# Two-layer trunk: gated linear recurrence, differential attention, convolutional gated MLP, final norm

A Trainium2 kernel in Tile, and a series of changes to it. Each change is traced through the code, then its result is given.

The kernel streams the weights in `w` as units of 16 blocks through `raw` (3 slots). ScalarE rounds each half unit to a float32r tile in `hi`, VectorE puts the remainder in `lo`, and TensorE consumes both in the order of `stream`, through `next_blocks` once `first_stage` is done. Most other work (convolution, recurrence, attention, norms, gating) is a step queued by `defer` for a given block count and issued by `run_due` between matmuls, so `state["blk"]` fixes where these steps stand in the program order of each engine. Temporaries share small rotating pools, such as `t2` with 8 slots and `ps_t` with 2 PSUM slots, and a tile takes its slot at its first write. Semaphores are generated from tile accesses; what the author controls is the issue order, the slot counts and the match between `stream` and its consumers.

## The inputs

The reference program's inputs, by name, type and shape:

~~~text
x: float32 [1, 256, 2048]
positions: int32 [1, 256]
attn_norm: float32 [2, 2048]
w_in: float32 [2, 2048, 5120]
lambda_q1: float32 [2, 64]
lambda_k1: float32 [2, 64]
lambda_q2: float32 [2, 64]
lambda_k2: float32 [2, 64]
subln: float32 [2, 128]
lru_conv_w: float32 [2, 4, 1024]
lru_conv_b: float32 [2, 1024]
gate_a_w: float32 [2, 8, 128, 128]
gate_a_b: float32 [2, 8, 128]
gate_x_w: float32 [2, 8, 128, 128]
gate_x_b: float32 [2, 8, 128]
lru_lambda: float32 [2, 1024]
lru_norm: float32 [2, 1024]
w_out: float32 [2, 2048, 2048]
mlp_norm: float32 [2, 2048]
w_up: float32 [2, 2048, 12288]
ffn_conv_w: float32 [2, 3, 12288]
ffn_conv_b: float32 [2, 12288]
w_down: float32 [2, 6144, 2048]
final_norm: float32 [2048]
~~~

## The kernel

This version passes the check below. Parts that the changes do not touch are left out, as marked.

~~~python
import math
from contextlib import ExitStack
import concourse.bass as bass
import concourse.tile as tile
from concourse import mybir
from concourse._compat import with_exitstack
F32 = mybir.dt.float32
F32R = mybir.dt.float32r
I32 = mybir.dt.int32
AF = mybir.ActivationFunctionType
ALU = mybir.AluOpType
AX = mybir.AxisListType
P = 128
D_MODEL = 2048
SEQ = 256
DEPTH = 2
HEADS = 8
QK_DIM = 64
V_DIM = 128
LRU = 1024
LT = LRU // P
D_FF = 6144
EPS = 1e-6
KD = D_MODEL // P
NPAIR = KD // 2
NPH = D_FF // P // 2
UB = 16
U_IN = 40
U_OUT = 16
U_UP = 96
U_DN = 48
U_LAYER = U_IN + U_OUT + U_UP + U_DN
C_LCW, C_LCB, C_GB, C_LAM, C_LN, C_LRU = 0, 32, 40, 56, 64, 72
C_AN, C_MN, C_SUB, C_FCW, C_FCB, C_LAYER = 72, 88, 104, 105, 393, 489
C_FN = DEPTH * C_LAYER
C_ALL = C_FN + 16
K_ID, K_MASK, K_INVF, K_SIGN, K_ALL = 0, 128, 256, 257, 258
LAM_INIT = [0.8 - 0.6 * math.exp(-0.3 * l) for l in range(DEPTH)]
TWO_PI = 2.0 * math.pi
# ... lines 40 to 42 left out
MAGIC = 12582912.0
TURNS = 4096.0
SB = 8
RUN = 16
HI_SHARE = 0.65
FIRST = 4
FINE = 2
LEAD = 4
FULL = (0, 1)
HI_LEAD = 5
LO_LEAD = 4
RAW_BUFS = 3
HI_BUFS = 7
LO_BUFS = 6
@with_exitstack
def trunk_kernel(ctx: ExitStack, tc: tile.TileContext, w, x, gains, pos, cst, kc, lamv, gw, out):
    nc = tc.nc
    pe, act, dve, pool, sync = nc.tensor, nc.scalar, nc.vector, nc.gpsimd, nc.sync
    const = ctx.enter_context(tc.tile_pool(name="const", bufs=1))
    rawp = ctx.enter_context(tc.tile_pool(name="raw", bufs=RAW_BUFS))
    hip = ctx.enter_context(tc.tile_pool(name="hi", bufs=HI_BUFS))
    lop = ctx.enter_context(tc.tile_pool(name="lo", bufs=LO_BUFS))
    xhp = ctx.enter_context(tc.tile_pool(name="xh", bufs=KD))
    actp = ctx.enter_context(tc.tile_pool(name="actp", bufs=24))
    t2 = ctx.enter_context(tc.tile_pool(name="t2", bufs=8))
    t1 = ctx.enter_context(tc.tile_pool(name="t1", bufs=3))
    rp = ctx.enter_context(tc.tile_pool(name="rp", bufs=1))
    sm = ctx.enter_context(tc.tile_pool(name="sm", bufs=16))
    ps_main = ctx.enter_context(tc.tile_pool(name="ps_main", bufs=2, space=bass.MemoryType.PSUM))
    ps_sc = ctx.enter_context(tc.tile_pool(name="ps_sc", bufs=1, space=bass.MemoryType.PSUM))
    ps_t = ctx.enter_context(tc.tile_pool(name="ps_t", bufs=2, space=bass.MemoryType.PSUM))
    def tmp2(name):
        return t2.tile([P, 2, SEQ + 3], F32, tag="t2", name=name)[:, :, 0:SEQ]
    def tmp1(name, n=SEQ):
        return t1.tile([P, SEQ], F32, tag="t1", name=name)[:, 0:n]
    def small(name, n):
        return sm.tile([P, 16], F32, tag="sm", name=name)[:, 0:n]
    gain_sb = const.tile([P, 2 * KD], F32, name="gain_sb")
    cst_sb = const.tile([P, C_ALL], F32, name="cst_sb")
    kc_sb = const.tile([P, K_ALL], F32, name="kc_sb")
    lam_sb = t2.tile([P, 2, SEQ + 3], F32, tag="t2", name="lam_sb").rearrange("p a b -> p (a b)")[
        :, 0:DEPTH * 4 * QK_DIM
    ]
    pos_sb = t1.tile([P, SEQ], I32, tag="t1", name="pos_sb")
    x_sb = [const.tile([P, 2, SEQ], F32, name=f"x{i}") for i in range(NPAIR)]
    trig_sb = const.tile([P, 2, SEQ], F32, name="trig_sb")
    ones = const.tile([P, 1], F32, name="ones")
    mones = const.tile([P, 1], F32, name="mones")
    mhalf = const.tile([P, 2], F32, name="mhalf")
    half_sb = const.tile([P, 1], F32, name="half_sb")
    hb_sb = const.tile([P, DEPTH, 2 * LT], F32, name="hb_sb")
    sp2_sb = const.tile([P, DEPTH, LT], F32, name="sp2_sb")
    decay_sb = const.tile([P, DEPTH, LT], F32, name="decay_sb")
    gsub_sb = const.tile([P, DEPTH], F32, name="gsub_sb")
    nlam_sb = const.tile([P, DEPTH], F32, name="nlam_sb")
    ident = kc_sb[:, K_ID:K_ID + P]
    def ccol(l, c, n=1):
        at = l * C_LRU + c if c < C_LRU else (DEPTH - 1) * C_LRU + l * (C_LAYER - C_LRU) + c
        return cst_sb[:, at:at + n]
    raw_t, hi_t, lo_t = {}, {}, {}
    half_unit = UB * P // 2
    PROJECTED = [(0, i) for i in range(NPAIR) if i not in FULL]
# ... lines 105 to 107 left out
    PROJECTED += rest
    stream = []
    for l in range(DEPTH):
        b = l * U_LAYER
        if l == 0:
            for i in range(KD // 2):
                quarter, part = divmod(i, 2)
                cols = slice(part * half_unit, (part + 1) * half_unit)
                stream.append([(b + quarter, cols), (b + 16 + quarter, cols)])
            order = [4, 5, 20, *range(6, 16), 21, 22, 23]
        else:
            order = [*range(0, 8)]
            for quarter in range(4):
                order += [16 + quarter, 8 + 2 * quarter, 9 + 2 * quarter]
            order += [20, 21, 22, 23]
        order += [*range(24, U_IN)]
        for half, i in PROJECTED:
            order += [U_IN + 8 * h + i for h in ((0, 1) if half is None else (half,))]
        order += [*range(U_IN + U_OUT, U_LAYER)]
        stream += [[(b + i, slice(0, UB * P))] for i in order]
    n_units = len(stream)
    state = {"load": 0, "hi": 0, "lo": 0, "blk": 0, "at": 0, "seq": 0, "side": 0, "hold": False}
    def new_raw(v):
        raw_t[v] = rawp.tile([P, UB * P], F32, tag="raw", name=f"raw{v}")
        return raw_t[v]
    def load_to(u):
        while state["load"] <= min(u, n_units - 1):
            v = state["load"]
            raw, at = new_raw(v), 0
            for unit, cols in stream[v]:
                n = cols.stop - cols.start
                sync.dma_start(out=raw[:, at:at + n], in_=w[unit, :, cols])
                at += n
            state["load"] += 1
    n_split = n_units * UB // SB
    def raw_part(v):
        ru, part = divmod(v, UB // SB)
        return raw_t[ru][:, part * SB * P:(part + 1) * SB * P]
    def hi_to(u):
        while state["hi"] <= min(u, n_split - 1):
            v = state["hi"]
            hi_t[v] = hip.tile([P, SB * P], F32R, tag="hi", name=f"hi{v}")
            act.activation(out=hi_t[v], in_=raw_part(v), func=AF.Copy)
            state["hi"] += 1
    def lo_to(u):
        while state["lo"] <= min(u, n_split - 1):
            v = state["lo"]
            lo_t[v] = lop.tile([P, SB * P], F32R, tag="lo", name=f"lo{v}")
            dve.tensor_tensor(out=lo_t[v], in0=raw_part(v), in1=hi_t[v].bitcast(F32), op=ALU.subtract)
            if (v + 1) % (UB // SB) == 0:
                raw_t.pop(v // (UB // SB))
            state["lo"] += 1
    deferred = []
    def defer(n, fn):
        state["seq"] += 1
        deferred.append((state["blk"] + n, state["seq"], fn))
    def steps(*pairs):
        for n, fn in pairs:
            defer(n, fn)
    def run_due(everything=False):
        while True:
            due = [d for d in deferred if everything or d[0] <= state["blk"]]
            if not due:
                return
# ... lines 172 to 174 left out
    def passed(blocks):
        state["blk"] += blocks
    def next_blocks(n, timed=True):
        b = state["at"]
        u, s = divmod(b, SB)
        if s == 0:
            hi_t.pop(u - 1, None)
            lo_t.pop(u - 1, None)
            lo_to(u)
        if state["hold"]:
            pass
        elif s == 0:
            hi_to(u + HI_LEAD)
        elif s == SB // 2:
            lo_to(u + LO_LEAD)
            load_to(state["lo"] // (UB // SB) + RAW_BUFS - 1)
        state["at"] += n
        if timed:
            run_due()
            passed(n)
        return hi_t[u][:, s * P:(s + n) * P], lo_t[u][:, s * P:(s + n) * P]
    def narrow_group(dst, table, keys):
        last = len(keys) - 1
        for i, key in enumerate(keys):
            wh, wl = next_blocks(1)
            o = table[key]
            pe.matmul(out=dst, lhsT=wh, rhs=o[:, 0], start=(i == 0), stop=False)
            pe.matmul(out=dst, lhsT=wh, rhs=o[:, 1], start=False, stop=False)
            pe.matmul(out=dst, lhsT=wl, rhs=o[:, 0], start=False, stop=(i == last))
    def wide_items(bank, table, keys, first=True, last=True):
        end = len(keys) - 1
        return [(bank, table, key, first and i == 0, last and i == end) for i, key in enumerate(keys)]
    def runs(items):
        for i in range(0, len(items), RUN):
            run(items[i:i + RUN])
    def run(items):
        sides = (0, 1) if state["side"] == 0 else (1, 0)
        state["side"] = sides[1]
        taken = []
        for side in sides:
            for i, (dst, table, key, first, last) in enumerate(items):
                if side == sides[0]:
                    taken.append(next_blocks(1, timed=False))
                run_due()
                if side == 0:
                    o = table[key].rearrange("p a b -> p (a b)")
                else:
# ... lines 222 to 227 left out
    def evacuate(pb, dst, wait=0):
        def second_halves():
            act.activation(out=dst, in_=pb[:, :, SEQ:], func=AF.Copy)
        def first_halves():
            dve.tensor_tensor(out=dst, in0=pb[:, :, 0:SEQ], in1=dst, op=ALU.add)
        steps((wait + 1, second_halves), (wait + 4, first_halves))
    def banks(name):
        return ps_main.tile([P, 2, 512], F32, tag="main", name=name)
    def tbank(name, n=512):
        return ps_t.tile([P, 512], F32, tag="t", name=name)[:, 0:n]
    xh = {}
    def split_high(pool_, tag, name, src, scale):
        t = pool_.tile([P, 2, SEQ], F32R, tag=tag, name=name)
        act.activation(out=t[:, 0], in_=src, func=AF.Copy, scale=scale)
        return t
    def split_low(t, src, scale):
        dve.scalar_tensor_tensor(
            out=t[:, 1], in0=src, scalar=scale, in1=t[:, 0].bitcast(F32), op0=ALU.mult, op1=ALU.subtract
        )
    class Sums:
        def __init__(self, name, width):
            self.name, self.width, self.n = name, width, 0
        def add(self, sq):
            if self.n == 0:
                self.acc = rp.tile([P, 2, SEQ], F32, tag="acc", name=f"acc_{self.name}", bufs=1)
                self.kept = sq
            elif self.n == 1:
                dve.tensor_tensor(out=self.acc, in0=self.kept, in1=sq, op=ALU.add)
                self.kept = None
            else:
                dve.tensor_tensor(out=self.acc, in0=self.acc, in1=sq, op=ALU.add)
            self.n += 1
        def fold(self):
            dve.tensor_tensor(out=self.acc[:, 0], in0=self.acc[:, 0], in1=self.acc[:, 1], op=ALU.add)
        def total(self):
            ps = tbank(f"ss_{self.name}", 2)
            for tb in range(2):
# ... lines 265 to 268 left out
        def column(self, sums):
# ... lines 270 to 274 left out
            self.col = rp.tile([P, 2], F32, tag=f"col_{self.name[0]}", name=f"col_{self.name}", bufs=2)
# ... lines 276 to 284 left out
        def to_row(self):
            pb = self.spread()
            self.row = rp.tile([P, SEQ], F32, tag=f"row_{self.name[0]}", name=f"row_{self.name}", bufs=1)
            act.activation(out=self.row, in_=pb, func=AF.Copy)
        def finish(self, start):
            steps((start, self.fold), (start + 8, self.total), (start + 17, self.to_row))
        def row2(self):
            return self.row.unsqueeze(1).to_broadcast([P, 2, SEQ])
    def setup_tables():
        n, f = tmp2("turns"), tmp2("rest")
        ang, many = tmp1("ang"), tmp1("many")
        def twice(t):
            return t.unsqueeze(1).to_broadcast([P, 2, SEQ])
        def angle():
            dve.tensor_copy(out=many, in_=pos_sb)
            dve.tensor_scalar(out=ang, in0=many, scalar1=kc_sb[:, K_INVF:K_INVF + 1], scalar2=None, op0=ALU.mult)
# ... lines 301 to 317 left out
        def reduced():
# ... lines 319 to 323 left out
            )
        def mirrored(side):
            pool.tensor_scalar(out=n, in0=f, scalar1=-1.0, scalar2=side * math.pi, op0=ALU.mult, op1=ALU.add)
        def folded(side):
            dve.tensor_tensor(out=f, in0=f, in1=n, op=ALU.min if side > 0 else ALU.max)
        def sines():
            act.activation(out=trig_sb, in_=f, func=AF.Sin)
        def signed():
            dve.tensor_scalar(
                out=trig_sb[:, 1], in0=trig_sb[:, 1], scalar1=kc_sb[:, K_SIGN:K_SIGN + 1], scalar2=None, op0=ALU.mult
            )
# ... lines 335 to 337 left out
        )
    def setup_decay():
        def both(c, n):
            return cst_sb[:, 0:DEPTH * C_LRU].rearrange("p (l c) -> p l c", l=DEPTH)[:, :, c:c + n]
        def vec(name):
            return small(name, DEPTH * LT).rearrange("p (l c) -> p l c", l=DEPTH)
        lam = both(C_LAM, LT)
        e, z, z2, q = (vec(name) for name in ("e", "z", "z2", "q"))
        def exps():
            act.activation(out=e, in_=lam, func=AF.Abs)
            act.activation(out=e, in_=e, func=AF.Exp, scale=-1.0)
# ... lines 349 to 365 left out
        steps((0, exps), (6, argument), (12, lambda: terms(8, 4)), (16, lambda: terms(4, 0)), (20, close))
    def setup_lambda():
        s = small("s", 2 * DEPTH)
        pairs = lam_sb.rearrange("p (m t b) -> p m t b", t=2, b=QK_DIM)
        def dots():
            pr = tmp2("pr")[:, 0].rearrange("p (m b) -> p m b", b=QK_DIM)
            dve.tensor_tensor(out=pr, in0=pairs[:, :, 0], in1=pairs[:, :, 1], op=ALU.mult)
            dve.reduce_sum(out=s, in_=pr, axis=AX.X)
        def exps():
            act.activation(out=s, in_=s, func=AF.Exp)
        def close():
            for l in range(DEPTH):
# ... lines 378 to 385 left out
                )
        steps((0, dots), (8, exps), (16, close))
    mixed = {}
    pair = {}
    def lru_front(l, j):
        i = j % 2
        if i == 0:
            pair.clear()
            for name in ("gl", "th", "bx"):
                pair[name] = actp.tile([P, 2, SEQ], F32, tag="a", name=f"{name}{l}_{j}")
            pair["xc"] = tmp2(f"xc{l}_{j}")
        both = dict(pair)
        xc, gl = both["xc"][:, i], both["gl"][:, i]
        xg = t2.tile([P, 2, SEQ + 3], F32, tag="t2", name=f"xg{l}_{j}")
        xs, body = xg[:, 0], xg[:, :, 3:]
        cw = ccol(l, C_LCW + 4 * j, 4)
        pool.memset(xs[:, 0:3], 0.0)
        def scaled():
            dve.tensor_tensor(out=body, in0=body, in1=norms["n"].row2(), op=ALU.mult)
        def first_tap():
            act.activation(out=xc, in_=xs[:, 0:SEQ], func=AF.Identity, scale=cw[:, 0:1], bias=ccol(l, C_LCB + j))
            act.activation(out=gl, in_=body[:, 1], func=AF.Gelu_apprx_tanh)
        def taps():
            for t in range(1, 4):
                dve.scalar_tensor_tensor(
                    out=xc, in0=xs[:, t:t + SEQ], scalar=cw[:, t:t + 1], in1=xc, op0=ALU.mult, op1=ALU.add
                )
        def start(n=0):
            steps((n + 6, scaled), (n + 9, first_tap), (n + 13, taps))
            if i:
                lru_back(l, j - 1, both, n + (25 if l else 27))
        return body, start
    def lru_back(l, j0, both, n):
        gl, th, bx, xc = (both[name] for name in ("gl", "th", "bx", "xc"))
        y = bx
        tl = {}
        def gates():
            tl["gp"] = [tbank(f"gp{l}_{j0 + i}") for i in range(2)]
            for i in range(2):
                for g in range(2):
                    pe.matmul(
                        out=tl["gp"][i][:, g * SEQ:(g + 1) * SEQ], lhsT=gate_w[g * LT + j0 + i], rhs=xc[:, i],
                        start=True, stop=True,
                    )
            if j0 == LT - 2:
                gate_w.clear()
        def tanhs(i):
            j, gp, tr = j0 + i, tl["gp"][i], th[:, i]
            if i == 0:
                tl["ti"], tl["u"] = tmp2(f"ti{l}_{j0}"), tmp2(f"u{l}_{j0}")
            sp, rate = sp2_sb[:, l, j:j + 1], decay_sb[:, l, j:j + 1]
            act.activation(out=tr, in_=gp[:, 0:SEQ], func=AF.Tanh, scale=0.5, bias=hb_sb[:, l, j:j + 1])
            act.activation(
                out=tl["ti"][:, i], in_=gp[:, SEQ:], func=AF.Tanh, scale=0.5, bias=hb_sb[:, l, LT + j:LT + j + 1]
            )
            act.activation(out=tl["u"][:, i], in_=tr, func=AF.Exp, scale=rate, bias=rate)
            act.activation(out=tr, in_=tr, func=AF.Tanh, scale=sp, bias=sp)
        def guess():
            act.activation(out=tl["u"], in_=tl["u"], func=AF.Identity, scale=0.5, bias=half_sb)
        def gated():
            dve.scalar_tensor_tensor(out=bx, in0=tl["ti"], scalar=1.0, in1=xc, op0=ALU.add, op1=ALU.mult)
        def invert():
            t, u = tl["ti"], tl["u"]
            dve.scalar_tensor_tensor(out=t, in0=th, scalar=1.0, in1=u, op0=ALU.add, op1=ALU.mult)
            dve.scalar_tensor_tensor(out=u, in0=t, scalar=2.0, in1=u, op0=ALU.subtract, op1=ALU.mult)
        def root():
            tl["sq"] = tmp2(f"sq{l}_{j0}")
            act.activation(out=tl["sq"], in_=th, func=AF.Sqrt)
        def decay():
            act.activation(out=th, in_=tl["u"], func=AF.Identity, scale=-2.0, bias=mones)
        def force():
            sq = tl["sq"]
            dve.scalar_tensor_tensor(out=sq, in0=sq, scalar=-1.0, in1=tl["u"], op0=ALU.mult, op1=ALU.mult)
            dve.tensor_tensor(out=bx, in0=sq, in1=bx, op=ALU.mult)
# ... lines 460 to 463 left out
                )
        def gate():
            dve.tensor_tensor(out=y, in0=tl["sq"], in1=gl, op=ALU.mult)
            lru_y[j0] = y
        def square():
            act.activation(out=gl, in_=y, func=AF.Square)
        def summed():
            lru_sums[l].add(gl)
            if j0 == LT - 2:
                lru_sums[l].finish(18)
                for p in range(0, LT, 2):
                    lru_split(l, p, 44 + 20 * p)
        steps(
            (n, gates), (n + 4, lambda: tanhs(0)), (n + 8, lambda: tanhs(1)), (n + 11, guess), (n + 12, root),
            (n + 19, gated), (n + 20, invert), (n + 24, decay), (n + 26, force), (n + 31, scans), (n + 34, gate),
            (n + 40, square), (n + 46, summed),
        )
    lru_y = {}
    def lru_split(l, j0, start):
        parts = {}
        def scaled():
            y = lru_y[j0]
            dve.tensor_tensor(out=y, in0=y, in1=lru_sums[l].row2(), op=ALU.mult)
        def high():
            for i in range(2):
                parts[i] = split_high(actp, "a", f"ml{l}_{j0 + i}", lru_y[j0][:, i], ccol(l, C_LN + j0 + i))
        def low():
            y = lru_y.pop(j0)
            for i in range(2):
                split_low(parts[i], y[:, i], ccol(l, C_LN + j0 + i))
                mixed[HEADS + j0 + i] = parts[i]
        steps((start, scaled), (start + 3, high), (start + 7, low))
    lru_sums = {}
    SEG = ((0, P), (P, 3 * P))
    vals = {}
    def attention(l, h, tabs):
        qk = tmp2(f"qk{l}_{h}")
        rot = tmp2(f"rot{l}_{h}")
        cr, sr = (tabs[:, i].unsqueeze(1).to_broadcast([P, 2, SEQ]) for i in range(2))
        mx = small(f"mx{l}_{h}", 4).rearrange("p (q c) -> p q c", q=2)
        tot = small(f"tot{l}_{h}", 4).rearrange("p (q c) -> p q c", q=2)
# ... lines 505 to 508 left out
        def turns():
            dve.stream_shuffle(rot, qk, [(i + 16) % 32 for i in range(32)])
            dve.tensor_tensor(out=qk, in0=qk, in1=cr, op=ALU.mult)
        def rope():
            dve.tensor_tensor(out=rot, in0=rot, in1=sr, op=ALU.mult)
            dve.tensor_tensor(out=qk, in0=qk, in1=rot, op=ALU.add)
        def scores():
            s = tl["s"] = ps_sc.tile([P, 2, 512], F32, tag="sc", name=f"s{l}_{h}")
# ... lines 517 to 532 left out
        def exps():
            s = tl["s"]
            tl["p"] = [
                actp.tile([P, 4 * P], F32, tag="a", name=f"pr{l}_{h}_{c}")[:, 0:3 * P] for c in range(2)
# ... lines 537 to 548 left out
        def second():
            p1 = tl["p"][1]
            for qb, (a, b) in enumerate(SEG):
                act.activation(out=p1[:, a:b], in_=p1[:, a:b], func=AF.Copy, scale=tot[:, qb, 1:2])
# ... lines 553 to 564 left out
        def turned():
            tl["at"] = t2.tile([P, 4 * P + 6], F32, tag="t2", name=f"at_sb{l}_{h}")[:, 0:3 * P]
            act.activation(out=tl["at"], in_=tl["tb"], func=AF.Copy)
        def values():
            at, ob = tl["at"], tbank(f"ob{l}_{h}", 2 * P)
            g, c = divmod(h, 4)
            v = [vals[g, tb][:, c * P:(c + 1) * P] for tb in range(2)]
            pe.matmul(out=ob[:, 0:P], lhsT=at[:, 0:P], rhs=v[0], start=True, stop=True)
            pe.matmul(out=ob[:, P:], lhsT=at[:, P:2 * P], rhs=v[0], start=True, stop=False)
            pe.matmul(out=ob[:, P:], lhsT=at[:, 2 * P:], rhs=v[1], start=False, stop=True)
            tl["ob"] = ob
        def squares():
            o = tl["o"] = tmp1(f"o{l}_{h}")
            for qb, r in enumerate(quarters):
                act.activation(out=o[:, r], in_=tl["ob"][:, r], func=AF.Square, accum_out=ss[:, qb:qb + 1])
        def mean():
            dve.tensor_scalar(out=ss, in0=ss, scalar1=1.0 / V_DIM, scalar2=EPS, op0=ALU.mult, op1=ALU.add)
            pool.tensor_tensor(out=rs, in0=ss, in1=mhalf, op=ALU.pow)
        def normed():
            for qb, r in enumerate(quarters):
                act.activation(out=tl["o"][:, r], in_=tl["ob"][:, r], func=AF.Copy, scale=rs[:, qb:qb + 1])
        def back():
            tb = tl["tb"] = tbank(f"ot{l}_{h}", SEQ)
            for qb, r in enumerate(quarters):
                pe.transpose(out=tb[:, r], in_=tl["o"][:, r], identity=ident)
        def high():
            tl["m"] = split_high(actp, "a", f"ma{l}_{h}", tl["tb"], gsub_sb[:, l:l + 1])
        def low():
            split_low(tl["m"], tl["tb"], gsub_sb[:, l:l + 1])
            mixed[h] = tl["m"]
        def start():
            if h == HEADS - 1:
                a, b, c = 19, 51, 83
            elif h == 0:
                a, b, c = 22, 63, 98
            else:
                a, b, c = 22, 54, 98
            steps(
                (5, turns), (8, rope), (a, scores), (a + 3, maxima), (a + 10, exps), (a + 16, weights),
                (a + 19, second), (a + 22, difference), (b, turn), (b + 3, turned), (b + 12, values), (b + 15, squares),
                (b + 19, mean), (b + 24, normed), (c, back), (c + 3, high), (c + 7, low),
            )
        return qk, start
    hidden = {}
    def mlp_front(l, i):
        us = t2.tile([P, 2, SEQ + 3], F32, tag="t2", name=f"us{l}_{i}")
        pool.memset(us[:, :, 1:3], 0.0)
        body = us[:, :, 3:]
        def scaled(s=None, source=None):
            dst, row = (body, norms["m"].row2()) if s is None else (body[:, s], norms["m"].row)
            dve.tensor_tensor(out=dst, in0=dst if source is None else source, in1=row, op=ALU.mult)
        cc = tmp2(f"cc{l}_{i}")
        tiles = (i, 2 * NPH + i)
        t = actp.tile([P, 2, SEQ], F32R, tag="a", name=f"h{l}_{i}")
# ... lines 619 to 629 left out
        def gelu():
            act.activation(out=cc[:, 0], in_=cc[:, 0], func=AF.Gelu_apprx_tanh)
        def close():
            dve.tensor_tensor(out=cc[:, 0], in0=cc[:, 0], in1=cc[:, 1], op=ALU.mult)
        def high():
            act.activation(out=t[:, 0], in_=cc[:, 0], func=AF.Copy)
        def low():
            dve.tensor_tensor(out=t[:, 1], in0=cc[:, 0], in1=t[:, 0].bitcast(F32), op=ALU.subtract)
            hidden[i] = t
        def start():
            steps(
                (5, scaled), (8, lambda: first_tap(0)), (8, lambda: first_tap(1)), (11, lambda: taps(0)),
                (12, lambda: taps(1)), (14, gelu), (18, close), (20, high), (23, low),
            )
# ... lines 644 to 658 left out
    def next_operand(k, gain, tag):
        xk = x_sb[k // 2][:, k % 2]
        xh[k] = split_high(xhp, "xh", f"xh{tag}_{k}", xk, gain)
        split_low(xh[k], xk, gain)
    def square_pair(i, sums):
        sq = tmp2(f"xq_{sums.name}_{i}")
        act.activation(out=sq, in_=x_sb[i], func=AF.Square)
        sums.add(sq)
    norms = {}
    features = range(KD)
    def wide_pair(name, made):
        pb = banks(name)
        runs([item for s in range(2) for item in wide_items(pb[:, s], xh, features)])
        evacuate(pb, made[0])
        made[1]()
    def value_step(pv, k, wh, wl):
        for tb in range(2):
            run_due()
# ... lines 677 to 681 left out
    def value_banks(l, g):
        return ps_sc.tile([P, 2, 512], F32, tag="sc", name=f"pv{l}_{g}")
    def value_quarter(l, g, quarter, pv):
        for k in range(4 * quarter, 4 * quarter + 4):
            wh, wl = next_blocks(4, timed=False)
            value_step(pv, k, wh, wl)
        if quarter == 3:
            defer(4, lambda: values_out(l, g, pv))
    def values_out(l, g, pv):
        for tb in range(2):
            v = actp.tile([P, 512], F32, tag="a", name=f"v{l}_{g}_{tb}")
            act.activation(out=v, in_=pv[:, tb], func=AF.Copy, scale=norms["n"].col[:, tb:tb + 1])
            vals[g, tb] = v
    def first_stage():
# ... lines 696 to 701 left out
        def part(table, u, g, k):
            at = (k % 2) * 4 * P
            return table[2 * u + g][:, at:at + 4 * P]
        def prepare(k):
# ... lines 706 to 712 left out
            for g in range(2):
                v = 2 * u + g
                if k % 2 == 0:
                    hi_t[v] = hip.tile([P, SB * P], F32R, tag="hi", name=f"hi{v}")
                    lo_t[v] = lop.tile([P, SB * P], F32R, tag="lo", name=f"lo{v}")
                at = (k % 2) * 4 * P
                raw = raw_part(v)[:, at:at + 4 * P]
                act.activation(out=part(hi_t, u, g, k), in_=raw, func=AF.Copy)
                dve.tensor_tensor(
                    out=part(lo_t, u, g, k), in0=raw, in1=part(hi_t, u, g, k).bitcast(F32), op=ALU.subtract
                )
        def recurrent(k, side):
            u = k // 2
            for s in range(4):
                run_due()
                dst = rb[s // 2][:, s % 2]
                if side == 0:
                    pe.matmul(
                        out=dst, lhsT=part(hi_t, u, 0, k)[:, s * P:(s + 1) * P], rhs=xh[k].rearrange("p a b -> p (a b)"),
                        start=(k == 0), stop=(k == KD - 1), skip_group_check=True,
                    )
                else:
                    pe.matmul(
                        out=dst[:, 0:SEQ], lhsT=part(lo_t, u, 0, k)[:, s * P:(s + 1) * P], rhs=xh[k][:, 0],
                        start=False, stop=False, skip_group_check=True,
                    )
                passed(HI_SHARE if side == 0 else 1.0 - HI_SHARE)
        def values(k):
            value_step(pv, k, part(hi_t, k // 2, 1, k), part(lo_t, k // 2, 1, k))
        for k in range(0, KD + LEAD, 2):
            if k < KD:
                prepare(k)
                prepare(k + 1)
                raw_t.pop(k // 2, None)
                square_pair(k // 2, n)
                load_to(k // 2 + RAW_BUFS)
                if k == KD - 2:
                    n.finish(32)
            if k >= LEAD:
                i = k - LEAD
                if i == 0:
                    for kk in (0, 1):
                        for side in range(2):
                            recurrent(kk, side)
                        values(kk)
                else:
                    for kk, side in ((i, 0), (i, 1), (i + 1, 1), (i + 1, 0)):
                        recurrent(kk, side)
                if i == KD - 2:
                    for j, (body, start) in enumerate(fronts):
                        evacuate(rb[j], body, 4 * j)
                        start(10 + 6 * j)
                if i:
                    for kk in (i, i + 1):
                        values(kk)
                for g in range(2):
                    hi_t.pop(i + g)
                    lo_t.pop(i + g)
                if i >= KD - 6:
                    hi_to(tiles + (i - KD + 6) + 1)
                    lo_to(tiles + (i - KD + 6))
        state["at"] = tiles * SB
        defer(4, lambda: values_out(0, 0, pv))
    gate_w = {}
    def load_gates(l):
        for i in range(4):
            t = actp.tile([P, 4, P], F32, tag="a", name=f"gw{l}_{i}")
            sync.dma_start(out=t, in_=gw[l][:, 4 * i:4 * i + 4])
            for b in range(4):
                gate_w[4 * i + b] = t[:, b]
    def later_inputs():
        load_gates(0)
        sync.dma_start(out=kc_sb[:, P:], in_=kc[:, P:])
        sync.dma_start(out=pos_sb, in_=pos[0].partition_broadcast(P))
        sync.dma_start(out=cst_sb[:, DEPTH * C_LRU:], in_=cst[:, DEPTH * C_LRU:])
        sync.dma_start(out=lam_sb, in_=lamv[0].partition_broadcast(P))
    def add_group(pb, k):
        xk = x_sb[k // 2][:, k % 2]
        for s in range(2):
            dve.tensor_tensor(out=xk, in0=pb[:, s * SEQ:(s + 1) * SEQ], in1=xk, op=ALU.add)
    def add_pair(pb, i):
        for s in range(2):
            dve.tensor_tensor(out=x_sb[i], in0=pb[:, :, s * SEQ:(s + 1) * SEQ], in1=x_sb[i], op=ALU.add)
    def final_gain(k):
        xk = x_sb[k // 2][:, k % 2]
        act.activation(out=xk, in_=xk, func=AF.Copy, scale=cst_sb[:, C_FN + k:C_FN + k + 1])
    def closing_norm(pb):
        n = norms["n"]
        ss = [tbank(f"ss_last_{tb}", 1) for tb in range(2)]
        sq = tmp2("sq_last")
        def add_square(s):
            act.activation(out=sq[:, s], in_=x_sb[-1][:, s], func=AF.Square)
        def add_sums(src, start=False, stop=False):
            for tb in range(2):
                pe.matmul(out=ss[tb], lhsT=src[:, tb * P:(tb + 1) * P], rhs=ones, start=start, stop=stop)
        add_square(0)
        final_gain(KD - 2)
        steps(
            (2, n.fold), (12, lambda: add_sums(n.acc[:, 0], start=True)), (14, lambda: add_sums(sq[:, 0])),
        )
        narrow_group(pb[:, 0:SEQ], hidden, range(NPH, 2 * NPH))
        dve.tensor_tensor(out=x_sb[-1][:, 1], in0=pb[:, 0:SEQ], in1=x_sb[-1][:, 1], op=ALU.add)
        add_square(1)
        add_sums(sq[:, 1], stop=True)
        final_gain(KD - 1)
        n.column(ss)
        rows = n.spread().unsqueeze(1).to_broadcast([P, 2, SEQ])
        for i in range(NPAIR):
            dve.tensor_tensor(out=x_sb[i], in0=x_sb[i], in1=rows, op=ALU.mult)
            (sync if i % 2 else nc.scalar).dma_start(out=out[:, 2 * i:2 * i + 2], in_=x_sb[i])
    def wake_clock():
        zeros = actp.tile([P, 2, SEQ], F32, tag="a", name="zeros")
        dve.memset(zeros, 0.0)
        woken = tbank("woken")
        for _ in range(2):
            pe.matmul(out=woken, lhsT=zeros[:, 0, 0:P], rhs=zeros, start=True, stop=True)
        seen = small("seen", 1)
        defer(8, lambda: dve.tensor_copy(out=seen, in_=woken[:, 0:1]))
    with tc.manual_schedule():
        nc.scalar.dma_start(out=gain_sb, in_=gains)
        for k in range(2 * FINE):
            u, part = divmod(k, 2)
            raw = new_raw(u) if part == 0 else raw_t[u]
            if k and part == 0:
                sync.dma_start(out=x_sb[u], in_=x[:, k:k + 2])
            for g in range(2):
                if k == 0:
                    sync.dma_start(out=x_sb[0][:, g], in_=x[:, g])
                unit, cols = stream[u][g]
                at = cols.start + part * 4 * P
                sync.dma_start(
                    out=raw[:, g * half_unit + part * 4 * P:g * half_unit + (part + 1) * 4 * P],
                    in_=w[unit, :, at:at + 4 * P],
                )
            del raw
        state["load"] = FINE
        sync.dma_start(out=cst_sb[:, 0:DEPTH * C_LRU], in_=cst[:, 0:DEPTH * C_LRU])
        for i in range(FINE, NPAIR):
            sync.dma_start(out=x_sb[i], in_=x[:, 2 * i:2 * i + 2])
            if i < RAW_BUFS:
                load_to(i)
        sync.dma_start(out=kc_sb[:, 0:P], in_=kc[:, 0:P])
        dve.memset(ones, 1.0)
        dve.memset(mones, -1.0)
        dve.memset(mhalf, -0.5)
        dve.memset(half_sb, 0.5)
        norms["n"] = Sums("n_first", D_MODEL)
        table = small("table", 1)
        act.activation(out=table, in_=ones, func=AF.Gelu_apprx_tanh)
        wake_clock()
        for l in range(DEPTH):
            last = l == DEPTH - 1
            lru_sums[l] = Sums(f"l{l}", LRU)
            norm = norms["n"]
            if l:
                load_gates(l)
            else:
                defer(24, later_inputs)
                defer(18, setup_decay)
                defer(64, setup_lambda)
                defer(150, setup_tables)
                first_stage()
            for j in range(0 if l else 2, LT):
                wide_pair(f"rb{l}_{j}", lru_front(l, j))
                if l and 3 <= j < LT - 1:
                    if j == 3:
                        pv = value_banks(l, 0)
                    value_quarter(l, 0, j - 3, pv)
                if l == 0 and j == 2:
                    pv = value_banks(l, 1)
                    value_quarter(l, 1, 0, pv)
            if l:
                pv = value_banks(l, 1)
            for quarter in range(1 - l, 4):
                value_quarter(l, 1, quarter, pv)
            tabs = rp.tile([P, 2, SEQ], F32, tag="tabs", name=f"tabs{l}", bufs=1)
            dve.tensor_tensor(out=tabs, in0=trig_sb, in1=norm.row2(), op=ALU.mult)
            for h in range(HEADS):
                wide_pair(f"qk{l}_{h}", attention(l, h, tabs))
            mn = norms["m"] = Sums(f"m{l}", D_MODEL)
            for n, (half, i) in enumerate(PROJECTED):
                if n == len(PROJECTED) - 1:
                    state["hold"] = True
                    for s in range(2):
                        k, pb = 2 * i + s, tbank(f"po{l}_{half}_{i}_{s}")
                        runs(wide_items(pb, mixed, range(HEADS)))
                        add_group(pb, k)
                        next_operand(k, ccol(l, C_MN + k), f"m{l}")
                    square_pair(i, mn)
                    state["hold"] = False
                    break
                pb = banks(f"po{l}_{half}_{i}")
                items = [[], []]
                for s in range(2):
                    if half != 1:
                        items[s] += [wide_items(pb[:, s], mixed, range(HEADS, HEADS + LT), last=half is not None)]
                    if half != 0:
                        items[s] += [wide_items(pb[:, s], mixed, range(HEADS), first=half is not None)]
                runs([item for parts in zip(*items) for part in parts for item in part])
                add_pair(pb, i)
                if half != 0:
                    for k in (2 * i, 2 * i + 1):
                        next_operand(k, ccol(l, C_MN + k), f"m{l}")
                    square_pair(i, mn)
            mixed.clear()
            mn.finish(13)
            for half in range(2):
                for i in range(half * NPH, (half + 1) * NPH):
                    made = mlp_front(l, i)
                    if i % NPH == NPH - 1:
                        made[2](lambda s: tbank(f"pu{l}_{i}_{s}"))
                    else:
                        wide_pair(f"pu{l}_{i}", made)
                if half:
                    norms["n"] = Sums("n_last" if last else f"n{l}", D_MODEL)
                keys = range(half * NPH, (half + 1) * NPH)
                def arrived(k):
                    if half and not last:
                        next_operand(k, ccol(l + 1, C_AN + k), f"n{l}")
                for i in range(NPAIR):
                    if i < NPAIR - 1:
                        pb = banks(f"pd{l}_{half}_{i}")
                        runs([item for s in range(2) for item in wide_items(pb[:, s], hidden, keys)])
                        add_pair(pb, i)
                        for k in (2 * i, 2 * i + 1):
                            arrived(k)
                    elif last and half:
                        pb = banks(f"pd{l}_{half}_{i}_0")[:, 0]
                        runs(wide_items(pb, hidden, keys))
                        add_group(pb, 2 * i)
                        break
                    else:
                        pb = [tbank(f"pd{l}_{half}_{i}_{s}") for s in range(2)]
                        both = [item for b in pb for item in wide_items(b, hidden, keys)]
                        runs(both[:2 * RUN])
                        defer(2, lambda k=2 * i, pb=pb: add_group(pb[0], k))
                        defer(4, lambda k=2 * i: arrived(k))
                        runs(both[2 * RUN:])
                        add_group(pb[1], 2 * i + 1)
                        arrived(2 * i + 1)
                    if half:
                        square_pair(i, norms["n"])
                        if last:
                            for k in (2 * i, 2 * i + 1):
                                final_gain(k)
                if not (last and half):
                    hidden.clear()
            if not last:
                norms["n"].finish(13)
        closing_norm(banks("pd_closing")[:, 0])
def _feature_order():
    rows = []
    for c in range(2):
        for quad in range(2):
            for half in range(2):
                rows += [c * QK_DIM + half * 32 + quad * 16 + i for i in range(16)]
    return rows
def _weight_stream(np, w_in, w_out, w_up, w_down):
    units = np.empty((DEPTH * U_LAYER, P, UB, P), np.float32)
    order = np.array(_feature_order())
    for l in range(DEPTH):
        b = l * U_LAYER
        wi = w_in[l].reshape(KD, P, U_IN, P)
# ... lines 976 to 983 left out
        for h in range(HEADS):
            units[b + 24 + 2 * h] = wi[:, :, h][:, :, order].transpose(1, 0, 2)
            units[b + 25 + 2 * h] = wi[:, :, HEADS + h][:, :, order].transpose(1, 0, 2)
        b += U_IN
        for half, rows in enumerate((slice(1024, 2048), slice(0, 1024))):
            wo = w_out[l][rows].reshape(8, P, 8, 2, P).transpose(2, 1, 3, 0, 4)
            units[b + 8 * half:b + 8 * half + 8] = wo.reshape(8, P, UB, P)
        b += U_OUT
        wu = w_up[l].reshape(KD, P, 2, 2 * NPH, P)
        wd = w_down[l].reshape(2, NPH, P, KD, P)
        for half in range(2):
            part = wu[:, :, :, half * NPH:(half + 1) * NPH].transpose(3, 2, 1, 0, 4)
            units[b:b + 2 * NPH] = part.reshape(2 * NPH, P, UB, P)
# ... lines 997 to 1001 left out
def _columns(np, a):
    a = np.asarray(a)
    return np.ascontiguousarray(a.reshape(-1, P).T)
# ... lines 1005 to 1008 left out
):
# ... lines 1010 to 1054 left out
    args = [
        nc.dram_tensor(n, a.shape, mybir.dt.from_np(a.dtype), kind="ExternalInput").ap() for n, a in arrays.items()
    ]
    args.append(nc.dram_tensor("out_0", (P, KD, SEQ), F32, kind="ExternalOutput").ap())
# ... lines 1059 to 1064 left out
~~~

## The check

Each version is built for the chip and then run in the instruction-level simulator with its race detector on. The run must end, and the outputs must be finite and agree with the reference within bounds. A version can fail by a data race (a PSUM bank conflict among them), a semaphore race, a deadlock, NaN or inf, wrong values, a read of memory that it has not written, or a refusal by the build. The simulator fills memory that was never written with NaN and refuses most reads of bytes that still belong to an earlier tile. Tile gives a tile its slot at its first write; tiles of one tag take their slots in the order in which the code first writes them, while other ready work may be reordered; a deadlock over slots is found when the kernel is built.

## Change 1, to the kernel above

~~~diff
--- before.py
+++ after.py
@@ -126,7 +126,7 @@
         order += [*range(U_IN + U_OUT, U_LAYER)]
         stream += [[(b + i, slice(0, UB * P))] for i in order]
     n_units = len(stream)
-    state = {"load": 0, "hi": 0, "lo": 0, "blk": 0, "at": 0, "seq": 0, "side": 0, "hold": False}
+    state = {"load": 0, "hi": 0, "lo": 0, "blk": 0, "at": 0, "seq": 0, "side": 0}
     def new_raw(v):
         raw_t[v] = rawp.tile([P, UB * P], F32, tag="raw", name=f"raw{v}")
         return raw_t[v]
@@ -181,9 +181,6 @@
             hi_t.pop(u - 1, None)
             lo_t.pop(u - 1, None)
             lo_to(u)
-        if state["hold"]:
-            pass
-        elif s == 0:
             hi_to(u + HI_LEAD)
         elif s == SB // 2:
             lo_to(u + LO_LEAD)
@@ -413,7 +410,7 @@
         def start(n=0):
             steps((n + 6, scaled), (n + 9, first_tap), (n + 13, taps))
             if i:
-                lru_back(l, j - 1, both, n + (25 if l else 27))
+                lru_back(l, j - 1, both, n + (25 if l else 30))
         return body, start
     def lru_back(l, j0, both, n):
         gl, th, bx, xc = (both[name] for name in ("gl", "th", "bx", "xc"))
@@ -470,9 +467,9 @@
         def summed():
             lru_sums[l].add(gl)
             if j0 == LT - 2:
-                lru_sums[l].finish(18)
+                lru_sums[l].finish(12)
                 for p in range(0, LT, 2):
-                    lru_split(l, p, 44 + 20 * p)
+                    lru_split(l, p, 36 + 20 * p)
         steps(
             (n, gates), (n + 4, lambda: tanhs(0)), (n + 8, lambda: tanhs(1)), (n + 11, guess), (n + 12, root),
             (n + 19, gated), (n + 20, invert), (n + 24, decay), (n + 26, force), (n + 31, scans), (n + 34, gate),
@@ -846,11 +843,11 @@
                 )
             del raw
         state["load"] = FINE
-        sync.dma_start(out=cst_sb[:, 0:DEPTH * C_LRU], in_=cst[:, 0:DEPTH * C_LRU])
         for i in range(FINE, NPAIR):
             sync.dma_start(out=x_sb[i], in_=x[:, 2 * i:2 * i + 2])
             if i < RAW_BUFS:
                 load_to(i)
+        sync.dma_start(out=cst_sb[:, 0:DEPTH * C_LRU], in_=cst[:, 0:DEPTH * C_LRU])
         sync.dma_start(out=kc_sb[:, 0:P], in_=kc[:, 0:P])
         dve.memset(ones, 1.0)
         dve.memset(mones, -1.0)
@@ -868,8 +865,8 @@
                 load_gates(l)
             else:
                 defer(24, later_inputs)
-                defer(18, setup_decay)
-                defer(64, setup_lambda)
+                defer(60, setup_decay)
+                defer(100, setup_lambda)
                 defer(150, setup_tables)
                 first_stage()
             for j in range(0 if l else 2, LT):
@@ -892,14 +889,12 @@
             mn = norms["m"] = Sums(f"m{l}", D_MODEL)
             for n, (half, i) in enumerate(PROJECTED):
                 if n == len(PROJECTED) - 1:
-                    state["hold"] = True
                     for s in range(2):
                         k, pb = 2 * i + s, tbank(f"po{l}_{half}_{i}_{s}")
                         runs(wide_items(pb, mixed, range(HEADS)))
                         add_group(pb, k)
                         next_operand(k, ccol(l, C_MN + k), f"m{l}")
                     square_pair(i, mn)
-                    state["hold"] = False
                     break
                 pb = banks(f"po{l}_{half}_{i}")
                 items = [[], []]
@@ -937,7 +932,7 @@
                         for k in (2 * i, 2 * i + 1):
                             arrived(k)
                     elif last and half:
-                        pb = banks(f"pd{l}_{half}_{i}_0")[:, 0]
+                        pb = tbank(f"pd{l}_{half}_{i}_0")
                         runs(wide_items(pb, hidden, keys))
                         add_group(pb, 2 * i)
                         break
@@ -959,7 +954,7 @@
                     hidden.clear()
             if not last:
                 norms["n"].finish(13)
-        closing_norm(banks("pd_closing")[:, 0])
+        closing_norm(tbank("pd_closing"))
 def _feature_order():
     rows = []
     for c in range(2):
~~~

The change removes `hold`, retimes `setup_decay`, `setup_lambda` and the recurrent steps, issues a `cst_sb` load later, and takes two closing accumulators from `tbank` instead of `banks`. Two things are to be checked: whether `sp2_sb`, `decay_sb` and `hb_sb` are written before `tanhs` reads them, and whether `pd_closing` and both `ss_last` tiles can get `ps_t` slots in PE program order.

`setup_decay` is due at block 60 and its last step, `(20, close)`, at 80. The first `tanhs(0)` belongs to fronts 0 and 1. These start after the `recurrent` work of 16 values of k, four blocks each, so at block 64 or later; front 1 then adds 16 + 30 + 4 = 50, giving 114 or more. The moved `cst_sb` load still stands in front of `first_stage`. This place holds.

`tbank` draws on `ps_t`, tag `t`, `bufs=2`. `narrow_group` writes `pb` from its first key, so `pd_closing` holds one slot until the `dve.tensor_tensor` into `x_sb[-1][:, 1]`, after all 24 keys. `add_sums(n.acc[:, 0], start=True)` is due 12 blocks into those keys. Its first matmul gives `ss_last_0` the second slot; its next needs a third, for `ss_last_1`.

`ss_last_0` is read by `n.column(ss)`, behind the group. `pd_closing` needs its `stop` matmul, which is queued behind the waiting one, and `tc.manual_schedule()` keeps the matmuls in the order of the code. Neither slot can come free: the build finds a deadlock.

Verdict: it deadlocks.

Result: the version deadlocked.

~~~text
DeadlockException: Deadlock detected!
Tile ss_last_1_20712 (needed by I-20754, InstMatmult from kernel.py::804) is waiting for a slot of tag 't' of pool 'ps_t' (bufs=2); all of that tag's slots are held by pd_closing_20710, ss_last_0_20711.
If the tiles on a line above must be live at the same time, raise bufs= for their tag or give some of them another tag.
  line 1054, in kernel: with tile.TileContext(nc) as tc:
~~~

## Change 2, to the kernel above

~~~diff
--- before.py
+++ after.py
@@ -761,7 +761,7 @@
                 if i == KD - 2:
                     for j, (body, start) in enumerate(fronts):
                         evacuate(rb[j], body, 4 * j)
-                        start(10 + 6 * j)
+                        start(6 + 6 * j)
                 if i:
                     for kk in (i, i + 1):
                         values(kk)
@@ -846,7 +846,6 @@
                 )
             del raw
         state["load"] = FINE
-        sync.dma_start(out=cst_sb[:, 0:DEPTH * C_LRU], in_=cst[:, 0:DEPTH * C_LRU])
         for i in range(FINE, NPAIR):
             sync.dma_start(out=x_sb[i], in_=x[:, 2 * i:2 * i + 2])
             if i < RAW_BUFS:
~~~

The change starts the steps of the first-stage `fronts` four blocks earlier and removes the `sync.dma_start` into `cst_sb[:, 0:DEPTH * C_LRU]` that precedes the loop of the remaining `x_sb` loads. Two things are to be checked: whether `norms["n"].row` is written before `scaled` in `lru_front` reads it, and whether every `cst_sb` column that `ccol` and `setup_decay` read has been written.

At k = 14, `n.finish(32)` puts `to_row` 32 + 17 = 49 blocks ahead. Before the fronts are evacuated come the `recurrent` work of k 10 to 15 and the `values` calls of k 10 to 13, each four weight blocks: 40. `scaled` of front 0 is due 6 + 6 = 12 further on, at 52, and that of front 1 at 58. The row is written at 49, so this place holds, with three blocks to spare.

`cst_sb` had two loads. The one left, in `later_inputs`, fills `cst_sb[:, DEPTH * C_LRU:]`, which is column 144 onward. Columns 0 to 143 now have no writer anywhere.

`setup_decay` takes `both(C_LAM, LT)` from `cst_sb[:, 0:DEPTH * C_LRU]`: columns 56 to 63 and 128 to 135. Deferred by 18, its `exps` issues `act.activation(out=e, in_=lam, func=AF.Abs)` long before `first_tap` reads `ccol(l, C_LCB + j)` from the same range. That activation reads bytes of `cst_sb` that were never written.

Verdict: it reads memory that it has not written, or goes out of bounds.

Result: the version read memory that it had not written, or went out of bounds.

~~~text
RuntimeError: Attempt to read data for sbuf tensor cst_sb_95 (id: 7) accessed memory that's uninitialized
~~~

## Change 3, to the kernel above

~~~diff
--- before.py
+++ after.py
@@ -472,7 +472,7 @@
             if j0 == LT - 2:
                 lru_sums[l].finish(18)
                 for p in range(0, LT, 2):
-                    lru_split(l, p, 44 + 20 * p)
+                    lru_split(l, p, 50 + 22 * p)
         steps(
             (n, gates), (n + 4, lambda: tanhs(0)), (n + 8, lambda: tanhs(1)), (n + 11, guess), (n + 12, root),
             (n + 19, gated), (n + 20, invert), (n + 24, decay), (n + 26, force), (n + 31, scans), (n + 34, gate),
@@ -747,7 +747,7 @@
                 square_pair(k // 2, n)
                 load_to(k // 2 + RAW_BUFS)
                 if k == KD - 2:
-                    n.finish(32)
+                    steps((24, n.fold), (40, n.total), (49, n.to_row))
             if k >= LEAD:
                 i = k - LEAD
                 if i == 0:
~~~

The change starts the `lru_split` steps later and spaces them wider, and replaces `n.finish(32)` with explicit steps that run `n.fold` eight blocks earlier while `n.total` and `n.to_row` keep their times. Two things are to be checked: whether `n.fold` follows the last `n.add` into `acc`, and whether all recurrent entries of `mixed` exist before the projection's `wide_items` are run.

`square_pair(k // 2, n)` stands a few lines above the new `steps` in the same loop pass and calls `sums.add(sq)` at once. By k = 14 it has run for pairs 0 to 7, all eight, so the last `dve.tensor_tensor` into `acc` is issued before `n.fold` is even deferred. Both are VectorE instructions on `acc`, and the tracked dependency orders them. `n.total` at 40 comes 16 blocks behind the fold, `n.to_row` at 49.

In layer 0 the last pair's `summed` runs 27 + 46 = 73 blocks after front 7 is evacuated. `lru_sums[l].finish(18)` writes the row 35 blocks later, ahead of the first `scaled` at 50. For p = 6, `low` runs at 50 + 132 + 7 = 189, which is 262 after the evacuation.

Between that evacuation and the projection lie three value quarters of 16 blocks and eight heads of 32, 304 in all. In layer 1 the sum is 25 + 46 + 189 = 260 against four quarters and eight heads, 320. Keys `HEADS` to `HEADS + LT - 1` are all in `mixed` in time. The later splits do not exhaust `actp` either: eight `ml` tiles and the last `bx`, next to four tiles of `vals`, eight `ma` and two `pr`, are 23 of 24 slots.

Verdict: it passes the check.

Result: the version passed the check.

## Change 4, on top of change 3

~~~diff
--- before.py
+++ after.py
@@ -413,7 +413,7 @@
         def start(n=0):
             steps((n + 6, scaled), (n + 9, first_tap), (n + 13, taps))
             if i:
-                lru_back(l, j - 1, both, n + (25 if l else 27))
+                lru_back(l, j - 1, both, n + 25)
         return body, start
     def lru_back(l, j0, both, n):
         gl, th, bx, xc = (both[name] for name in ("gl", "th", "bx", "xc"))
@@ -470,9 +470,9 @@
         def summed():
             lru_sums[l].add(gl)
             if j0 == LT - 2:
-                lru_sums[l].finish(18)
+                lru_sums[l].finish(12)
                 for p in range(0, LT, 2):
-                    lru_split(l, p, 50 + 22 * p)
+                    lru_split(l, p, 36 + 20 * p)
         steps(
             (n, gates), (n + 4, lambda: tanhs(0)), (n + 8, lambda: tanhs(1)), (n + 11, guess), (n + 12, root),
             (n + 19, gated), (n + 20, invert), (n + 24, decay), (n + 26, force), (n + 31, scans), (n + 34, gate),
~~~

The change starts layer 0's `lru_back` two blocks earlier, and in both layers moves `lru_sums[l].finish` and the `lru_split` steps earlier. Two things are to be checked: whether `lru_sums[l].row` is written before `scaled` in `lru_split` reads it, and whether the `t2` and `ps_t` tiles, in their new first-write order, get slots whose release does not depend on later work.

`finish(12)` puts `fold` at 12, `total` at 20 and `to_row` at 29 after the last `summed`. The `lru_split` calls start at 36, 76, 116 and 156, so `row` is written seven blocks before the first `scaled` reads it.

For `t2`, let E be the evacuation of front 3. `root` of pair 2 now comes at E + 37, `first_tap` of front 4 at E + 41, `gated` at E + 44, `taps` of front 4 at E + 45. When `xc0_4` is first written, `xc0_2`, `ti0_2`, `u0_2`, `sq0_2`, `xg0_4` and `xg0_5` are live: six of eight. Should `turns` and `rest` fill the pool, `gated` frees `xc0_2`; it stands ahead of `taps` on VectorE, and the ScalarE work it needs is queued before `first_tap`.

In `ps_t`, `gates` takes both slots at E + 25, and `tanhs` has read them by E + 33. In the last pair, `total` follows at 25 + 46 + 20 = 91 and `to_row` at 100. Head 0's `turn` is due at 143 in layer 0 and 159 in layer 1, so no attention tile competes for those slots.

Verdict: it passes the check.

Result: the version passed the check.

## Change 5, on top of change 3

~~~diff
--- before.py
+++ after.py
@@ -114,7 +114,7 @@
                 quarter, part = divmod(i, 2)
                 cols = slice(part * half_unit, (part + 1) * half_unit)
                 stream.append([(b + quarter, cols), (b + 16 + quarter, cols)])
-            order = [4, 5, 20, *range(6, 16), 21, 22, 23]
+            order = [*range(4, 16), 20, 21, 22, 23]
         else:
             order = [*range(0, 8)]
             for quarter in range(4):
~~~

The change moves unit 20 in layer 0's `order` from behind units 4 and 5 to behind unit 15, and leaves the code that consumes the stream as it is. Two things are to be checked: whether every layer 0 unit still appears exactly once in `stream`, and whether `order` matches the sequence in which `wide_pair` and `value_quarter` take blocks through `next_blocks`.

The first loop over `KD // 2` puts units 0 to 3 and 16 to 19 into `stream` in halves. The new `order` adds 4 to 15 and 20 to 23, and `range(24, U_IN)` follows. Each layer 0 input unit is there exactly once and `n_units` is the same, so loads, slots and splits balance and nothing stalls.

The consumers take blocks by position, with no check of the unit. `wide_pair` for j = 2 uses 32 blocks, units 4 and 5. Then `if l == 0 and j == 2:` runs `value_quarter(l, 1, 0, pv)`, which takes the next 16 blocks. That unit is now 6, a recurrent unit, where the first quarter of value group 1 belongs.

From there every front is one unit off: j = 3 gets 7 and 8, j = 4 gets 9 and 10, and so on to j = 7, which gets 15 and the value unit 20. Quarters 1 to 3 meet 21 to 23 again. All blocks are 128 columns wide, so every matmul is legal, and fronts 3 to 7 and value group 1 are finite but wrong.

Verdict: it gives wrong values.

Result: the version gave wrong values.

~~~text
output 0 (1, 256, 2048): relative error 1.113e+00 (under 2e-2 is asked for); farthest at (0, 136, 885): 28.481550216674805 for -14.984580039978027
~~~
